# A change to a kernel

A Trainium2 kernel in Tile for eight cores. Each change is traced through the code before it is run; then its result is given, and at the end why.

## The inputs

From the reference program:

~~~python
D_MODEL = 1024
BATCH = 1
SEQ = 1024
DEPTH = 2
HEAD_DIM = 64
EPS = 1e-6
NEG_INF = -1e30
A_HEADS = 8
A_BRANCHES = ((128, 1), (512, 4), (2048, 16))
T5_BUCKETS = 32
T5_MAX_DIST = 1024
B_HEADS = 8
B_Q_RANK = 768
B_KV_RANK = 256
B_NOPE = 64
B_ROPE = 32
B_V = 64
ROPE_BASE = 10000.0
ATTN_BLOCK = 128
C_GROUPS = 8
C_GROUP_W = 64
C_CHUNK = 128
C_WIDTH = C_GROUPS * C_GROUP_W
D_HEADS = 8
GRID_W = 64
NA_ROWS = 8
NA_COLS = 16
FFN_HIDDEN = -(-8 * D_MODEL // (3 * 256)) * 256
A_WIDTH = A_HEADS * HEAD_DIM
D_WIDTH = D_HEADS * HEAD_DIM
EVEN_IN = 3 * A_WIDTH + B_Q_RANK + B_KV_RANK + B_ROPE
EVEN_MIX = A_WIDTH + B_HEADS * B_V
ODD_IN = 2 * C_WIDTH + 3 * D_WIDTH
ODD_MIX = C_WIDTH + D_WIDTH
N_EVEN = (DEPTH + 1) // 2
N_ODD = DEPTH // 2
kernel_name = 'hybrid_dilated_mla_gmlp_natten_encoder'
_drawn_inputs = setup_float32
def setup_float32(seed: int = 0) -> dict:
    key = jax.random.key(0)
    ks = jax.random.split(key, 20)
    def nrm(k, shape, scale):
        return jax.random.normal(k, shape, jnp.float32) * scale
    def gain(k, shape):
        return 1.0 + 0.05 * jax.random.normal(k, shape, jnp.float32)
    return {
        'x': nrm(ks[0], (BATCH, SEQ, D_MODEL), 1.0),
        't5_bias': nrm(ks[1], (T5_BUCKETS, A_HEADS), 0.2),
        'norm_mix': gain(ks[2], (DEPTH, D_MODEL)),
        'norm_ffn': gain(ks[3], (DEPTH, D_MODEL)),
        'ev_w_in': nrm(ks[4], (N_EVEN, D_MODEL, EVEN_IN), D_MODEL ** -0.5),
        'ev_q_gain': gain(ks[5], (N_EVEN, B_Q_RANK)),
        'ev_kv_gain': gain(ks[6], (N_EVEN, B_KV_RANK)),
        'ev_w_uq': nrm(ks[7], (N_EVEN, B_Q_RANK, B_HEADS * (B_NOPE + B_ROPE)), B_Q_RANK ** -0.5),
        'ev_w_ukv': nrm(ks[8], (N_EVEN, B_KV_RANK, B_HEADS * (B_NOPE + B_V)), B_KV_RANK ** -0.5),
        'ev_w_out': nrm(ks[9], (N_EVEN, EVEN_MIX, D_MODEL), EVEN_MIX ** -0.5),
        'od_w_in': nrm(ks[10], (N_ODD, D_MODEL, ODD_IN), D_MODEL ** -0.5),
        'od_v_gain': gain(ks[11], (N_ODD, C_WIDTH)),
        'od_w_s': nrm(ks[12], (N_ODD, C_GROUPS, C_CHUNK, C_CHUNK), C_CHUNK ** -0.5),
        'od_b_s': nrm(ks[13], (N_ODD, C_GROUPS, C_CHUNK), 0.1),
        'od_rpb': nrm(ks[14], (N_ODD, D_HEADS, 2 * NA_ROWS - 1, 2 * NA_COLS - 1), 0.2),
        'od_w_out': nrm(ks[15], (N_ODD, ODD_MIX, D_MODEL), ODD_MIX ** -0.5),
        'ffn_w_gu': nrm(ks[16], (DEPTH, D_MODEL, 2 * FFN_HIDDEN), D_MODEL ** -0.5),
        'ffn_w_down': nrm(ks[17], (DEPTH, FFN_HIDDEN, D_MODEL), FFN_HIDDEN ** -0.5),
        'final_gain': gain(ks[18], (D_MODEL,)),
    }
def setup_float32(seed=0):
    import zlib
    import numpy as np
    out = dict(_drawn_inputs(seed))
    spreads = {}
    factors = {'ev_q_gain': 8.0,
     'ev_kv_gain': 8.0,
     'od_v_gain': 42.95,
     'od_rpb': 46.394,
     't5_bias': 8.0,
     'norm_ffn': 5.379,
     'od_b_s': 21.325}
    for name, (base, spread) in spreads.items():
        noise = np.random.default_rng([zlib.crc32(name.encode()), seed]).standard_normal(out[name].shape)
        drawn = base * np.exp(spread * noise) if base else spread * noise
        out[name] = __import__('jax').numpy.asarray(drawn.astype(out[name].dtype))
    for name, factor in factors.items():
        out[name] = (out[name] * factor).astype(out[name].dtype)
    return out
def setup_inputs():
    return {k: jnp.asarray(v).astype(jnp.bfloat16) for k, v in setup_float32(0).items()}
~~~

## The kernel

This version passes the check below. Parts that the changes do not touch are left out, as marked.

~~~python
import math
import numpy as np
import ml_dtypes
import concourse.bass as bass
from concourse import mybir
BF = mybir.dt.bfloat16
F32 = mybir.dt.float32
HF = mybir.dt.float16
ACT = mybir.ActivationFunctionType
ALU = mybir.AluOpType
AX = mybir.AxisListType
ALL8 = ("core_a", "core_b", "hbm")
EPS = 1e-6
NEG = -1e30
G8 = [list(range(8))]
LNEXP = "natural_log_exp_and_others"
GELU = "gelu_apprx_tanh_and_others"
SILU = "silu_and_others"
def input_shard_spec():
    return {
        "x": (None, ALL8, None),
        "t5_bias": (None, ALL8),
        "od_rpb": (None, ALL8, None, None),
        "ffn_w_down": (None, ALL8, None),
    }
def _t5_bucket(rel):
    nb, max_exact = 16, 8
    n = np.abs(rel)
    large = max_exact + (np.log(np.maximum(n, 1) / max_exact) / math.log(1024 / max_exact) * (nb - max_exact)).astype(np.int64)
    large = np.minimum(large, nb - 1)
    return (rel > 0) * nb + np.where(n < max_exact, n, large)
def _bias_rows():
    w = np.arange(2048)
    out = np.zeros((34, 4096), np.float32)
    for part, off in ((0, w - 1023), (1, 1023 - w)):
        cnt = (np.abs(off) <= 64).astype(int) + ((off % 4 == 0) & (np.abs(off) <= 256)) + (off % 16 == 0)
        cnt = np.where(np.abs(off) <= 1023, cnt, 0)
        b = _t5_bucket(off)
        cols = part * 2048 + w
        out[b, cols] = 1.0
        lg = np.where(cnt > 0, np.log(np.maximum(cnt, 1)), NEG).astype(np.float32)
        hi = lg.astype(ml_dtypes.bfloat16).astype(np.float32)
        out[32, cols] = hi
        out[33, cols] = np.where(cnt > 0, lg - hi, 0.0)
    return out.astype(ml_dtypes.bfloat16)
def _na_masks():
    m = np.zeros((128, 6, 384), np.float32)
    kbs = (0, 8, 32)
    qbs = (0, 16, 48)
    for rh in range(2):
        for c in range(3):
            for p in range(128):
                qr, qc = rh * 8 + p // 16, qbs[c] + p % 16
                r0 = min(max(qr - 4, 0), 8)
                c0 = min(max(qc - 8, 0), 48)
                for kr in range(12):
                    row = kr + 4 * rh
                    for kc in range(32):
                        col = kbs[c] + kc
                        ok = r0 <= row < r0 + 8 and c0 <= col < c0 + 16
                        m[p, rh * 3 + c, kr * 32 + kc] = 0.0 if ok else NEG
    return m[::-1].copy().astype(ml_dtypes.bfloat16)
def _rope():
    pos = np.arange(1024, dtype=np.float32)
    inv = (1.0 / (np.float32(10000.0) ** (np.arange(0, 32, 2, dtype=np.float32) / np.float32(32)))).astype(np.float32)
    ang = pos[:, None] * inv[None, :]
    return np.concatenate([np.cos(ang), np.sin(ang)], 1).astype(np.float32)
def kernel(tc, ins, outs):
    nc = tc.nc
    out = outs[0]
    pid = nc.sync.partition_id()
    def dconst(arr, name):
        return nc.inline_tensor(arr, name=name)
    c_id = dconst(np.eye(128, dtype=np.float32).astype(ml_dtypes.bfloat16), "c_id")
    c_flip = dconst(np.eye(128, dtype=np.float32)[::-1].copy().astype(ml_dtypes.bfloat16), "c_flip")
    c_t5 = dconst(_bias_rows(), "c_t5")
    c_na = dconst(_na_masks(), "c_na")
    c_rope = dconst(_rope(), "c_rope")
    e8 = np.zeros((8, 512), np.float32)
    for g in range(8):
        e8[g, g * 64:(g + 1) * 64] = 1.0
    c_e8 = dconst(e8.astype(ml_dtypes.bfloat16), "c_e8")
    d_t5 = nc.dram_tensor("d_t5", [2, 2048], BF)
    d_rpb = nc.dram_tensor("d_rpb", [24, 64], BF)
    with tc.sbuf_pool(name="sb", bufs=1) as sb, tc.sbuf_pool(name="wk", bufs=2) as wk, \
            tc.psum_pool(name="ps", bufs=1) as ps:
        def big(nm):
            return ps.tile([128, 1024], F32, name=nm, tag="big", bufs=3)
        def sm(nm, dt=F32):
            return ps.tile([128, 512 if dt == F32 else 1024], dt, name=nm, tag="sm", bufs=2)
        chain = []
        SYNC = mybir.DependencyInfo(mybir.DependencyClass.Sync, mybir.DependencyReason.DATA)
        def bulk(out, in_, depth=3):
            d = nc.sync.dma_start(out=out, in_=in_)
            if len(chain) >= depth:
                tc.add_manual_dep(d.ins, chain[-depth].ins.name, SYNC, reason="weight stream window")
            chain.append(d)
        last_act, pend = [None], [None]
        ORDER = mybir.DependencyInfo(mybir.DependencyClass.NoSync, mybir.DependencyReason.DATA)
        def act_f(*a, **kw):
            i = nc.scalar.activation(*a, **kw)
            if pend[0] is not None:
                tc.add_manual_dep(i.ins, pend[0].ins.name, ORDER, reason="table set before use")
                pend[0] = None
            last_act[0] = i
            return i
        def set_act(name):
            i = nc.scalar.preload_act_table_set(name)
            if last_act[0] is not None:
                tc.add_manual_dep(i.ins, last_act[0].ins.name, ORDER, reason="table set after last use")
            pend[0] = i
        xs = sb.tile([128, 1024], BF, name="xs")
        nc.sync.dma_start(out=xs[:], in_=ins["x"][0])
        ident = sb.tile([128, 128], BF, name="ident")
        nc.sync.dma_start(out=ident[:], in_=c_id[:, :])
        identh = sb.tile([128, 128], HF, name="identh")
        nc.vector.tensor_copy(identh[:], ident[:])
        WIN = (0, 8, 24, 32)
        selw = sb.tile([128, 256], HF, name="selw")
        for w, ws in enumerate(WIN):
            nc.gpsimd.tensor_copy(selw[:, w * 64:(w + 1) * 64].rearrange("p (r c) -> p r c", r=2), ident[:].rearrange("p (r c) -> p r c", r=2)[:, :, ws:ws + 32])
        flip = sb.tile([128, 128], BF, name="flip")
        nc.sync.dma_start(out=flip[:], in_=c_flip[:, :])
        def bcast(ap, n, nm):
            t = sb.tile([128, n], BF, name=nm, tag="g%d" % max(n, 768), bufs=2 if n == 1024 else 1)
            nc.sync.dma_start(out=t[:], in_=ap.partition_broadcast(128))
            return t
        g_mix0 = bcast(ins["norm_mix"][0], 1024, "g_mix0")
        t5s = sb.tile([34, 1], BF, name="t5s")
        nc.vector.memset(t5s[:], 1.0)
        nc.sync.dma_start(out=t5s[0:32, :], in_=ins["t5_bias"][:, :])
        win = sb.tile([128, 8, 2592], BF, name="win", tag="win")
        w0 = ins["ev_w_in"][0].rearrange("(k p) n -> p k n", p=128)
        for k in range(4):
            bulk(win[:, k, 0:1536], w0[:, k, 0:1536])
        c5 = sb.tile([34, 4096], BF, name="c5", tag="wo")
        bulk(c5[:], c_t5[:, :])
        for k in range(4, 8):
            bulk(win[:, k, 0:1536], w0[:, k, 0:1536])
        for k in range(8):
            bulk(win[:, k, 1536:2592], w0[:, k, 1536:2592])
        g_q = bcast(ins["ev_q_gain"][0], 768, "g_q")
        g_kv = bcast(ins["ev_kv_gain"][0], 256, "g_kv")
        rope = sb.tile([128, 32], F32, name="rope")
        nc.sync.dma_start(out=rope[:], in_=c_rope[bass.ds(pid * 128, 128), :])
        wuq = sb.tile([128, 6, 768], BF, name="wuq", tag="t9")
        uqs = ins["ev_w_uq"][0].rearrange("(k p) n -> p k n", p=128)
        for k in range(0, 6, 2):
            bulk(wuq[:, k:k + 2, :], uqs[:, k:k + 2, :])
        wukv = sb.tile([128, 2, 1024], BF, name="wukv", tag="t4a")
        ukvs = ins["ev_w_ukv"][0].rearrange("(k p) n -> p k n", p=128)
        for k in range(2):
            bulk(wukv[:, k, :], ukvs[:, k, :])
        eps_t = sb.tile([128, 1], F32, name="eps_t")
        nc.vector.memset(eps_t[:], EPS)
        set_act(LNEXP)
        t5v = sb.tile([1, 4096], BF, name="t5v", tag="wg")
        for hb in range(4):
            p = big("t5p")
            for q in range(2):
                nc.tensor.matmul(p[0:1, q * 512:(q + 1) * 512], t5s[:], c5[:, (hb * 2 + q) * 512:(hb * 2 + q + 1) * 512], start=True, stop=True)
            if hb % 2:
                nc.scalar.copy(t5v[:, hb * 1024:(hb + 1) * 1024], p[0:1, :])
            else:
                nc.vector.tensor_copy(t5v[:, hb * 1024:(hb + 1) * 1024], p[0:1, :])
        nc.gpsimd.dma_start(out=d_t5[:, :].rearrange("a b -> (a b)").unsqueeze(0), in_=t5v[:])
        toep = []
        for i in range(2):
            t = sb.tile([128, 1920], BF, name=f"toep{i}", tag=f"toep{i}")
            nc.gpsimd.dma_start(out=t[:], in_=bass.AP(d_t5, i * 2048, [[1, 128], [1, 1920]]))
            toep.append(t)
        def rstd(src_parts, n, nm):
            acc = wk.tile([128, len(src_parts)], F32, name="rs_acc", tag="rs_acc", bufs=4)
            for i, s in enumerate(src_parts):
                junk = wk.tile([128, 1024], BF, name="junk", tag="junk", bufs=1)
                act_f(junk[:, 0:s.free_size()], s, ACT.Square, accum_out=acc[:, i:i + 1])
            if len(src_parts) > 1:
                nc.vector.tensor_add(acc[:, 0:1], acc[:, 0:1], acc[:, 1:2])
            r = wk.tile([128, 1], F32, name="rs_r", tag="rs_r", bufs=4)
            act_f(r[:], acc[:, 0:1], ACT.Ln, bias=eps_t[:], scale=1.0 / n)
            act_f(r[:], r[:], ACT.Exp, scale=-0.5)
            return r
        def transposes(src, nblk, dst, nm):
            p = sm("tr", src.dtype)
            idn = ident if src.dtype == BF else identh
            for k in range(nblk):
                nc.tensor.transpose(p[:, k * 128:(k + 1) * 128], src[:, k * 128:(k + 1) * 128], idn[:])
            d = dst.rearrange("p k t -> p (k t)")
            h = nblk * 64
            nc.vector.tensor_copy(d[:, 0:h], p[:, 0:h])
            nc.scalar.copy(d[:, h:2 * h], p[:, h:2 * h])
        def sq_acc(x, lo, hi, acc, i):
            junk = wk.tile([128, 1024], BF, name="junk", tag="junk", bufs=1)
            act_f(junk[:, lo:hi], x[:, lo:hi], ACT.Square, accum_out=acc[:, i:i + 1])
        def rstd_of(acc, n, parts):
            if parts > 1:
                tot = wk.tile([128, 1], F32, name="rs_t", tag="rs_t", bufs=4)
                nc.vector.tensor_reduce(tot[:], acc[:, 0:parts], axis=AX.X, op=ALU.add)
                acc = tot
            r = wk.tile([128, 1], F32, name="rs_r", tag="rs_r", bufs=4)
            act_f(r[:], acc[:, 0:1], ACT.Ln, bias=eps_t[:], scale=1.0 / n)
            act_f(r[:], r[:], ACT.Exp, scale=-0.5)
            return r
        def new_acc():
            return wk.tile([128, 4], F32, name="rs_acc4", tag="rs_acc4", bufs=2)
        def norm_T(xin, r, gain, pieces):
            h = wk.tile([128, 1024], HF, name="h", tag="h", bufs=1)
            p = sm("trn", HF)
            for q in range(2):
                s = slice(q * 512, q * 512 + 512)
                nc.vector.scalar_tensor_tensor(h[:, s], xin[:, s], r[:], gain[:, s], ALU.mult, ALU.mult)
                for k in range(q * 4, q * 4 + 4):
                    nc.tensor.transpose(p[:, k * 128:(k + 1) * 128], h[:, k * 128:(k + 1) * 128], identh[:])
                for j in (2 * q, 2 * q + 1):
                    d = pieces[j].rearrange("p k t -> p (k t)")
                    if j % 2:
                        nc.vector.tensor_copy(d, p[:, j * 256:(j + 1) * 256])
                    else:
                        nc.scalar.copy(d, p[:, j * 256:(j + 1) * 256])
        def new_hT(nm):
            return [wk.tile([128, 2, 128], HF, name=f"hT{j}", tag=f"hT{j}", bufs=1) for j in range(4)]
        def xchg(dst, src, **kw):
            with tc.collective(replica_groups=G8, shared_outs=[dst], sems=1) as cc:
                (recv,) = cc.sems
                inc = cc.remote_dma_broadcast_einops(dst, src, remote_sem=recv, **kw)
                cc.wait_inc(recv, inc, acquire=[dst])
        def a2a(dst, src):
            xchg(dst, src, rearrange="R p S f -> S p R f")
        def attn_max(at, hf):
            qT, kT, dk, bias = at["q"], at["k"], at["dk"], at["bias"]
            negm = wk.tile([128, 4], F32, name="negm", tag="negm", bufs=4)
            for ii in range(4):
                i = hf * 4 + ii
                s = big("S")
                for q in range(2):
                    c = slice(q * 512, q * 512 + 512)
                    nc.tensor.matmul(s[:, c], qT[0:dk, i * 128:(i + 1) * 128], kT[0:dk, c], start=True, stop=bias is None)
                    if bias is not None:
                        o = (7 - i) * 128 + q * 512
                        nc.tensor.matmul(s[:, c], flip[:], bias[0][:, o:o + 512], start=False, stop=True)
                nc.vector.tensor_reduce(negm[:, ii:ii + 1], s[:], axis=AX.X, op=ALU.max, negate=True)
            negb = wk.tile([128, 4], HF, name="negb", tag="negb", bufs=4)
            nc.vector.tensor_copy(negb[:], negm[:])
            p = sm("mrow")
            for i in range(4):
                nc.tensor.matmul(p[0:1, i * 128:(i + 1) * 128], negb[:, i:i + 1], ident[:], start=True, stop=True)
            nc.scalar.copy(qT[dk:dk + 1, hf * 512:(hf + 1) * 512], p[0:1, :])
        def normalize(po, o_lo, dst, src=lambda a: a):
            d_lo = 64 - o_lo
            rec = wk.tile([128, 512], F32, name="rec", tag="rec")
            act_f(rec[o_lo:o_lo + 64, :], po[d_lo:d_lo + 64, :], ACT.Ln)
            act_f(rec[o_lo:o_lo + 64, :], rec[o_lo:o_lo + 64, :], ACT.Exp, scale=-1.0)
            nc.vector.tensor_tensor(dst, src(po[o_lo:o_lo + 64, :]), src(rec[o_lo:o_lo + 64, :]), ALU.mult)
        def attn_out(at, hf, osend):
            qT, kT, dk, bias, vaug, o_lo = at["q"], at["k"], at["dk"], at["bias"], at["v"], at["o_lo"]
            po = sm("po")
            qs = slice(hf * 512, hf * 512 + 512)
            for jp in range(4):
                s = big("St")
                for jj in range(2):
                    j = jp * 2 + jj
                    c = slice(jj * 512, jj * 512 + 512)
                    nc.tensor.matmul(s[:, c], kT[0:dk + 1, j * 128:(j + 1) * 128], qT[0:dk + 1, qs], start=True, stop=bias is None)
                    if bias is not None:
                        o = (7 - j) * 128 + hf * 512
                        nc.tensor.matmul(s[:, c], flip[:], bias[1][:, o:o + 512], start=False, stop=True)
                pT = wk.tile([128, 1024], HF, name="pT", tag="pT", bufs=4)
                act_f(pT[:], s[:], ACT.Exp)
                for jj in range(2):
                    j = jp * 2 + jj
                    nc.tensor.matmul(po[:], vaug[:, j, :], pT[:, jj * 512:(jj + 1) * 512], start=j == 0, stop=j == 7)
            normalize(po, o_lo, osend[o_lo:o_lo + 64, qs])
        acc0 = new_acc()
        sq_acc(xs, 0, 1024, acc0, 0)
        hTp = new_hT("n0")
        norm_T(xs, rstd_of(acc0, 1024, 1), g_mix0, [t[:] for t in hTp])
        sA = sb.tile([128, 8, 192], HF, name="sA", tag="sA")
        pb = big("pA")
        pA = [pb[:, 0:512], pb[:, 512:1024], sm("pA2")[:]]
        for k in range(8):
            for c in range(3):
                nc.tensor.matmul(pA[c], hTp[k // 2][:, k % 2, :], win[:, k, c * 512:(c + 1) * 512], start=k == 0, stop=k == 7)
        for c in range(3):
            src = pA[c].rearrange("p (h f) -> p h f", h=8)
            if c == 0:
                nc.scalar.mul(sA[:, :, 0:64], src, 0.125)
            else:
                nc.vector.tensor_copy(sA[:, :, c * 64:(c + 1) * 64], src)
        rA = sb.tile([128, 8, 192], HF, name="rA", tag="rA")
        a2a(rA[:], sA[:])
        pb = big("pq")
        pq0, pq1, pkv = pb[:, 0:512], pb[:, 512:1024], sm("pkv")[:]
        for k in range(8):
            for p, lo, n in ((pkv, 2304, 288), (pq0, 1536, 384), (pq1, 1920, 384)):
                nc.tensor.matmul(p[:, 0:n], hTp[k // 2][:, k % 2, :], win[:, k, lo:lo + n], start=k == 0, stop=k == 7)
        cn = sb.tile([128, 1024], HF, name="cn", tag="t2c")
        rq = rstd([pq0[:, 0:384], pq1[:, 0:384]], 768, "rq")
        rkv = rstd([pkv[:, 0:256]], 256, "rkv")
        nc.vector.scalar_tensor_tensor(cn[:, 0:384], pq0[:, 0:384], rq[:], g_q[:, 0:384], ALU.mult, ALU.mult)
        nc.vector.scalar_tensor_tensor(cn[:, 384:768], pq1[:, 0:384], rq[:], g_q[:, 384:768], ALU.mult, ALU.mult)
        nc.vector.scalar_tensor_tensor(cn[:, 768:1024], pkv[:, 0:256], rkv[:], g_kv[:], ALU.mult, ALU.mult)
        kpe = sb.tile([128, 32], F32, name="kpe")
        nc.vector.tensor_copy(kpe[:], pkv[:, 256:288])
        cT = sb.tile([128, 8, 128], HF, name="cT", tag="t2d")
        transposes(cn[:], 8, cT[:], "cT")
        sM = sb.tile([128, 8, 256], HF, name="sM", tag="t4b")
        qtok = sb.tile([128, 8, 96], F32, name="qtok", tag="t3")
        SC = 96.0 ** -0.5
        for c in range(2):
            p = sm("pu")
            for k in range(6):
                nc.tensor.matmul(p[:, 0:384], cT[:, k, :], wuq[:, k, c * 384:(c + 1) * 384], start=k == 0, stop=k == 5)
            nc.scalar.mul(qtok[:, c * 4:(c + 1) * 4, :], p[:, 0:384].rearrange("p (h f) -> p h f", h=4), SC)
        for c in range(2):
            p = sm("pv")
            for k in range(2):
                nc.tensor.matmul(p[:], cT[:, 6 + k, :], wukv[:, k, c * 512:(c + 1) * 512], start=k == 0, stop=k == 1)
            src = p[:].rearrange("p (h f) -> p h f", h=4)
            nc.vector.tensor_copy(sM[:, c * 4:(c + 1) * 4, 96:160], src[:, :, 0:64])
            nc.vector.tensor_copy(sM[:, c * 4:(c + 1) * 4, 192:256], src[:, :, 64:128])
        cosb = rope[:, 0:16].unsqueeze(1).to_broadcast([128, 8, 16])
        sinb = rope[:, 16:32].unsqueeze(1).to_broadcast([128, 8, 16])
        t1 = sb.tile([128, 8, 16], F32, name="t1")
        t2 = sb.tile([128, 8, 16], F32, name="t2")
        nc.gpsimd.tensor_copy(sM[:, :, 0:64], qtok[:, :, 0:64])
        x1, x2 = qtok[:, :, 64:80], qtok[:, :, 80:96]
        nc.vector.tensor_mul(t1[:], x1, cosb)
        nc.vector.tensor_mul(t2[:], x2, sinb)
        nc.vector.tensor_sub(sM[:, :, 64:80], t1[:], t2[:])
        nc.vector.tensor_mul(t1[:], x1, sinb)
        nc.vector.tensor_mul(t2[:], x2, cosb)
        nc.vector.tensor_add(sM[:, :, 80:96], t1[:], t2[:])
        kr = sb.tile([128, 4, 16], F32, name="kr")
        kro = sb.tile([128, 32], HF, name="kro")
        k1, k2 = kpe[:, 0:16], kpe[:, 16:32]
        nc.vector.tensor_mul(kr[:, 0, :], k1, rope[:, 0:16])
        nc.vector.tensor_mul(kr[:, 1, :], k2, rope[:, 16:32])
        nc.vector.tensor_mul(kr[:, 2, :], k1, rope[:, 16:32])
        nc.vector.tensor_mul(kr[:, 3, :], k2, rope[:, 0:16])
        nc.vector.tensor_sub(kro[:, 0:16], kr[:, 0, :], kr[:, 1, :])
        nc.vector.tensor_add(kro[:, 16:32], kr[:, 2, :], kr[:, 3, :])
        nc.vector.tensor_copy(sM[:, :, 160:192], kro[:].unsqueeze(1).to_broadcast([128, 8, 32]))
        rM = sb.tile([128, 8, 256], HF, name="rM", tag="act")
        a2a(rM[:], sM[:])
        osend = sb.tile([128, 1024], HF, name="osend", tag="osend")
        mixT = sb.tile([128, 8, 128], HF, name="mixT", tag="t2e")
        def qk_heads(r, nm):
            qT = sb.tile([65, 1024], HF, name="qT_" + nm, tag="qT_a")
            kT = sb.tile([65, 1024], HF, name="kT_" + nm, tag="kT_a")
            nc.vector.memset(kT[64:65, :], 1.0)
            p = sm("trq", HF)
            for b in range(8):
                nc.tensor.transpose(p[:, b * 128:(b + 1) * 128], r[:, b, 0:128], identh[:])
            nc.vector.tensor_copy(qT[0:64, :], p[0:64, :])
            nc.scalar.copy(kT[0:64, :], p[64:128, :])
            return qT, kT
        qTa, kTa = qk_heads(rA, "l0")
        va = sb.tile([128, 8, 128], HF, name="va", tag="va")
        nc.vector.memset(va[:, :, 64:128], 1.0)
        nc.vector.tensor_copy(va[:, :, 0:64], rA[:, :, 128:192])
        atA = dict(q=qTa, k=kTa, dk=64, bias=toep, v=va, o_lo=0)
        attn_max(atA, 0)
        attn_max(atA, 1)
        attn_out(atA, 0, osend)
        qTm = sb.tile([97, 1024], HF, name="qTm", tag="t2a")
        kTm = sb.tile([97, 1024], HF, name="kTm", tag="t2b")
        nc.vector.memset(kTm[96:97, :], 1.0)
        p = sm("trm", HF)
        for b in range(8):
            nc.tensor.transpose(p[0:96, b * 128:(b + 1) * 128], rM[:, b, 0:96], identh[:])
        nc.vector.tensor_copy(qTm[0:96, :], p[0:96, :])
        p = sm("trm", HF)
        for b in range(8):
            nc.tensor.transpose(p[0:96, b * 128:(b + 1) * 128], rM[:, b, 96:192], identh[:])
        nc.scalar.copy(kTm[0:96, :], p[0:96, :])
        vm = sb.tile([128, 8, 128], HF, name="vm", tag="t2f")
        nc.vector.memset(vm[:, :, 0:64], 1.0)
        nc.vector.tensor_copy(vm[:, :, 64:128], rM[:, :, 192:256])
        atM = dict(q=qTm, k=kTm, dk=96, bias=None, v=vm, o_lo=64)
        attn_max(atM, 0)
        attn_out(atA, 1, osend)
        attn_max(atM, 1)
        attn_out(atM, 0, osend)
        attn_out(atM, 1, osend)
        a2a(mixT[:], osend[:].rearrange("p (s t) -> p s t", s=8))
        wo0 = sb.tile([128, 8, 1024], BF, name="wo0", tag="wo")
        wsrc = ins["ev_w_out"][0]
        for i in range(2):
            v4 = wsrc[i * 512:(i + 1) * 512, :].rearrange("(h p) d -> p h d", p=64)
            for h in range(0, 8, 4):
                bulk(wo0[i * 64:(i + 1) * 64, h:h + 4, :], v4[:, h:h + 4, :])
        def load_ffn(l):
            wg = sb.tile([128, 8, 704], BF, name=f"wg{l}", tag="wg")
            src = ins["ffn_w_gu"][l].rearrange("(k p) n -> p k n", p=128)
            for k in range(0, 8, 4):
                bulk(wg[:, k:k + 4, 0:352], src[:, k:k + 4, bass.ds(pid * 352, 352)])
                bulk(wg[:, k:k + 4, 352:704], src[:, k:k + 4, bass.ds(pid * 352 + 2816, 352)])
            wd = sb.tile([128, 3, 1024], BF, name=f"wd{l}", tag="wd")
# ... lines 399 to 405 left out
        x1t = sb.tile([128, 1024], F32, name="x1t", tag="xres", bufs=2)
# ... lines 407 to 414 left out
        def ffn(xin, acc, w, nm):
# ... lines 416 to 419 left out
            hall = [sb.tile([128, 8, 256], HF, name=f"hall{j}_" + nm, tag=f"hall{j}") for j in range(4)]
            with tc.collective(replica_groups=G8, shared_outs=[t[:] for t in hall], sems=4) as cc:
                incs = [cc.remote_dma_broadcast_einops(hall[j][:], hTs[j][:].rearrange("p k t -> p (k t)"), remote_sem=cc.sems[j], repeat="R p f -> S p R f") for j in range(4)]
                for j in range(4):
                    cc.wait_inc(cc.sems[j], incs[j], acquire=[hall[j][:]])
            hv = [t[:].rearrange("p r (k t) -> p r k t", k=2) for t in hall]
            act = sb.tile([128, 3, 1024], HF, name="act_" + nm, tag="act")
            def gu_mm(p, m, half, k):
                mw = 128 if m < 2 else 96
                for o, off in ((0, 0), (512, 352)):
                    nc.tensor.matmul(p[0:mw, o:o + 512].rearrange("p (r t) -> p r t", r=4), wg[:, k, off + m * 128:off + m * 128 + mw], hv[k // 2][:, half * 4:(half + 1) * 4, k % 2, :], start=k == 0, stop=k == 7)
            def gu_act(p, m, half):
                mw = 128 if m < 2 else 96
                sg = wk.tile([128, 512], HF, name="sg", tag="pT", bufs=4)
                act_f(sg[0:mw, :], p[0:mw, 0:512], ACT.Silu)
                nc.vector.tensor_tensor(act[0:mw, m, half * 512:(half + 1) * 512], p[0:mw, 512:1024], sg[0:mw, :], ALU.mult)
# ... lines 436 to 448 left out
            part = [sb.tile([128, 8, 256], HF, name=f"part{j}_" + nm, tag=f"part{j}") for j in range(4)]
            pin = [sb.tile([128, 8, 256], HF, name=f"pin{j}_" + nm, tag=f"hall{j}") for j in range(4)]
# ... lines 451 to 463 left out
            with tc.collective(replica_groups=G8, shared_outs=[t[:] for t in pin], sems=4) as cc:
                incs = [cc.remote_dma_broadcast_einops(pin[j][:], part[j][:], remote_sem=cc.sems[j], rearrange="R p S f -> S p R f") for j in range(4)]
                for j in range(4):
                    cc.wait_inc(cc.sems[j], incs[j], acquire=[pin[j][:]])
            xo = sb.tile([128, 1024], F32, name="xo_" + nm, tag="xres", bufs=2)
            acc2 = new_acc()
# ... lines 470 to 477 left out
        x2, acc2 = ffn(x1t, acc1, ffw0, "f0")
        g_mix1 = bcast(ins["norm_mix"][1], 1024, "g_mix1")
        win1 = sb.tile([128, 8, 2592], BF, name="win1", tag="win")
        w1 = ins["od_w_in"][0].rearrange("(k p) n -> p k n", p=128)
        for lo, hi in ((1024, 2560), (0, 1024)):
# ... lines 483 to 485 left out
        wsr = sb.tile([128, 8, 128], BF, name="wsr", tag="t2c")
        nc.sync.dma_start(out=wsr[:], in_=ins["od_w_s"][0].rearrange("g i j -> i g j"))
        bs = sb.tile([8, 128], BF, name="bs")
        nc.sync.dma_start(out=bs[:], in_=ins["od_b_s"][0])
        e8t = sb.tile([8, 512], BF, name="e8t")
        nc.sync.dma_start(out=e8t[:], in_=c_e8[:, :])
        namask = sb.tile([128, 6, 384], BF, name="namask", tag="toep1")
        nc.sync.dma_start(out=namask[:], in_=c_na[:, :, :])
        rp = sb.tile([24, 64], BF, name="rp")
# ... lines 495 to 497 left out
        nat = sb.tile([128, 16, 48], BF, name="nat", tag="t3")
        for qr in range(8):
            nc.sync.dma_start(out=nat[qr * 16:(qr + 1) * 16, :, :], in_=bass.AP(d_rpb, qr * 64, [[1, 16], [64, 16], [1, 48]]))
        nbias = sb.tile([128, 6, 384], BF, name="nbias", tag="toep0")
# ... lines 502 to 507 left out
        wsT = sb.tile([128, 8, 128], BF, name="wsT", tag="t2d")
        transposes(wsr[:].rearrange("p g j -> p (g j)"), 8, wsT[:], "wsT")
        wo1c = sb.tile([128, 4, 1024], BF, name="wo1c", tag="t9")
# ... lines 511 to 513 left out
        wo1d = sb.tile([64, 8, 1024], BF, name="wo1d", tag="wo")
# ... lines 515 to 521 left out
        sD = sb.tile([128, 8, 192], HF, name="sD", tag="sA")
        pb = big("pD")
# ... lines 524 to 530 left out
        rD = sb.tile([128, 8, 192], HF, name="rD", tag="rA")
        a2a(rD[:], sD[:])
        u = sb.tile([128, 512], HF, name="u", tag="va")
        v = sb.tile([128, 512], F32, name="v", tag="t2e")
# ... lines 535 to 540 left out
        st = sb.tile([128, 6], F32, name="st")
        mv = sb.tile([128, 2], F32, name="mv")
        nc.vector.bn_stats(st[:], v[:])
        nc.vector.bn_aggr(mv[:], st[:])
        rv = sb.tile([128, 1], F32, name="rv")
        act_f(rv[:], mv[:, 1:2], ACT.Ln, bias=eps_t[:])
        act_f(rv[:], rv[:], ACT.Exp, scale=-0.5)
        qTd = sb.tile([65, 1024], HF, name="qTd", tag="qT_a")
        kTd = sb.tile([65, 2048], HF, name="kTd", tag="t4b")
        nc.gpsimd.memset(kTd[64:65, :], 1.0)
        vda = sb.tile([128, 16, 128], HF, name="vda", tag="t4a")
# ... lines 552 to 561 left out
        pv = big("vwin")
# ... lines 563 to 568 left out
        CT = (0, 1, 1, 2)
        negm = sb.tile([128, 8], F32, name="negmD")
        negb = sb.tile([128, 8], HF, name="negbD")
        dsend = sb.tile([64, 1024], HF, name="dsend", tag="t2a")
# ... lines 573 to 589 left out
        vn = sb.tile([128, 512], HF, name="vn", tag="t2f")
# ... lines 591 to 595 left out
        cmix = sb.tile([128, 512], HF, name="cmix", tag="kT_a")
        nc.vector.tensor_tensor(cmix[:], p[:], u[:], ALU.mult)
        cmT = sb.tile([128, 4, 128], HF, name="cmT")
        transposes(cmix[:], 4, cmT[:], "cmT")
        for rh in range(2):
            po = sm("poD")
            for cp in range(2):
# ... lines 603 to 611 left out
                pT = wk.tile([128, 1024], HF, name="pTD", tag="pT", bufs=4)
# ... lines 613 to 621 left out
        dT = sb.tile([64, 8, 128], HF, name="dT", tag="t2b")
        a2a(dT[:], dsend[:].rearrange("p (s t) -> p s t", s=8))
        x3 = sb.tile([128, 1024], F32, name="x3", tag="xres", bufs=2)
# ... lines 625 to 637 left out
        y = [wk.tile([128, 256], BF, name=f"y{j}", tag=f"hT{j}", bufs=1) for j in range(4)]
        yall = [sb.tile([128, 8, 256], BF, name=f"yall{j}", tag=f"part{j}") for j in range(4)]
# ... lines 640 to 642 left out
        with tc.collective(replica_groups=G8, shared_outs=[t[:] for t in yall], sems=4) as cc:
            incs = [cc.remote_dma_broadcast_einops(yall[j][:], y[j][:], remote_sem=cc.sems[j], repeat="R p f -> S p R f") for j in range(4)]
            for j in range(4):
                cc.wait_inc(cc.sems[j], incs[j], acquire=[yall[j][:]])
        ov = out[0].rearrange("(r p) d -> p r d", p=128)
        for j in range(4):
            nc.sync.dma_start(out=ov[:, :, j * 256:(j + 1) * 256], in_=yall[j][:])
~~~

## The check

Each version is built for the chip and then run in the instruction-level simulator with its race detector on. The run must end, and the outputs must be finite and agree with the reference within bounds. A version can fail by a data race, a semaphore race, a deadlock, NaN or inf, wrong values, a read of memory that it has not written, or a refusal by the build. The simulator fills memory that was never written with NaN and refuses most reads of bytes that still belong to an earlier tile. Tile gives a tile its slot at its first write; tiles of one tag take their slots in the order in which the code first writes them, while other ready work may be reordered; a deadlock over slots is found when the kernel is built.

## Change 1, to the kernel above

~~~diff
--- before.py
+++ after.py
@@ -65,6 +65,10 @@
     inv = (1.0 / (np.float32(10000.0) ** (np.arange(0, 32, 2, dtype=np.float32) / np.float32(32)))).astype(np.float32)
     ang = pos[:, None] * inv[None, :]
     return np.concatenate([np.cos(ang), np.sin(ang)], 1).astype(np.float32)
+def _rope_t():
+    t = _rope().T * np.float32(96.0 ** -0.5)
+    cos, sin = t[0:16], t[16:32]
+    return np.ascontiguousarray(np.concatenate([cos, cos, -sin, sin], 0)).astype(np.float32)
 def kernel(tc, ins, outs):
     nc = tc.nc
     out = outs[0]
@@ -76,6 +80,7 @@
     c_t5 = dconst(_bias_rows(), "c_t5")
     c_na = dconst(_na_masks(), "c_na")
     c_rope = dconst(_rope(), "c_rope")
+    c_ropet = dconst(_rope_t(), "c_ropet")
     e8 = np.zeros((8, 512), np.float32)
     for g in range(8):
         e8[g, g * 64:(g + 1) * 64] = 1.0
@@ -125,32 +130,29 @@
             t = sb.tile([128, n], BF, name=nm, tag="g%d" % max(n, 768), bufs=2 if n == 1024 else 1)
             nc.sync.dma_start(out=t[:], in_=ap.partition_broadcast(128))
             return t
-        g_mix0 = bcast(ins["norm_mix"][0], 1024, "g_mix0")
+        c5 = sb.tile([34, 4096], BF, name="c5", tag="wo")
+        nc.sync.dma_start(out=c5[:], in_=c_t5[:, :])
         t5s = sb.tile([34, 1], BF, name="t5s")
         nc.vector.memset(t5s[:], 1.0)
         nc.sync.dma_start(out=t5s[0:32, :], in_=ins["t5_bias"][:, :])
-        win = sb.tile([128, 8, 2592], BF, name="win", tag="win")
+        g_mix0 = bcast(ins["norm_mix"][0], 1024, "g_mix0")
+        cw = sb.tile([128, 8, 1056], BF, name="cw", tag="win")
         w0 = ins["ev_w_in"][0].rearrange("(k p) n -> p k n", p=128)
-        for k in range(4):
-            bulk(win[:, k, 0:1536], w0[:, k, 0:1536])
-        c5 = sb.tile([34, 4096], BF, name="c5", tag="wo")
-        bulk(c5[:], c_t5[:, :])
-        for k in range(4, 8):
-            bulk(win[:, k, 0:1536], w0[:, k, 0:1536])
         for k in range(8):
-            bulk(win[:, k, 1536:2592], w0[:, k, 1536:2592])
+            bulk(cw[:, k, :], w0[:, k, 1536:2592])
+        wA = sb.tile([128, 8, 192], BF, name="wA", tag="sA")
+        for i in range(3):
+            bulk(wA[:, :, i * 64:(i + 1) * 64], w0[:, :, bass.ds(pid * 64 + i * 512, 64)])
         g_q = bcast(ins["ev_q_gain"][0], 768, "g_q")
         g_kv = bcast(ins["ev_kv_gain"][0], 256, "g_kv")
         rope = sb.tile([128, 32], F32, name="rope")
         nc.sync.dma_start(out=rope[:], in_=c_rope[bass.ds(pid * 128, 128), :])
-        wuq = sb.tile([128, 6, 768], BF, name="wuq", tag="t9")
-        uqs = ins["ev_w_uq"][0].rearrange("(k p) n -> p k n", p=128)
-        for k in range(0, 6, 2):
-            bulk(wuq[:, k:k + 2, :], uqs[:, k:k + 2, :])
-        wukv = sb.tile([128, 2, 1024], BF, name="wukv", tag="t4a")
-        ukvs = ins["ev_w_ukv"][0].rearrange("(k p) n -> p k n", p=128)
-        for k in range(2):
-            bulk(wukv[:, k, :], ukvs[:, k, :])
+        wq = sb.tile([128, 6, 128], BF, name="wq", tag="t2c")
+        bulk(wq[:, :, 0:96], ins["ev_w_uq"][0].rearrange("(k p) n -> p k n", p=128)[:, :, bass.ds(pid * 96, 96)])
+        wkv = sb.tile([128, 2, 128], BF, name="wkv", tag="wkv")
+        bulk(wkv[:], ins["ev_w_ukv"][0].rearrange("(k p) n -> p k n", p=128)[:, :, bass.ds(pid * 128, 128)])
+        ropet = sb.tile([128, 1024], F32, name="ropet", tag="t9")
+        bulk(ropet[64:128, :], c_ropet[:, :])
         eps_t = sb.tile([128, 1], F32, name="eps_t")
         nc.vector.memset(eps_t[:], EPS)
         set_act(LNEXP)
@@ -169,6 +171,17 @@
             t = sb.tile([128, 1920], BF, name=f"toep{i}", tag=f"toep{i}")
             nc.gpsimd.dma_start(out=t[:], in_=bass.AP(d_t5, i * 2048, [[1, 128], [1, 1920]]))
             toep.append(t)
+        toepn = sb.tile([128, 1920], BF, name="toepn", tag="act")
+        def flip_toep():
+            for lo, hi in ((0, 1024), (1024, 1920)):
+                p = big("tfl")
+                for o in range(lo, hi, 512):
+                    n = min(512, hi - o)
+                    nc.tensor.matmul(p[:, o - lo:o - lo + n], flip[:], toep[0][:, o:o + n], start=True, stop=True)
+                if lo:
+                    nc.scalar.copy(toepn[:, lo:hi], p[:, 0:hi - lo])
+                else:
+                    nc.vector.tensor_copy(toepn[:, lo:hi], p[:, 0:hi - lo])
         def rstd(src_parts, n, nm):
             acc = wk.tile([128, len(src_parts)], F32, name="rs_acc", tag="rs_acc", bufs=4)
             for i, s in enumerate(src_parts):
@@ -226,21 +239,26 @@
                 cc.wait_inc(recv, inc, acquire=[dst])
         def a2a(dst, src):
             xchg(dst, src, rearrange="R p S f -> S p R f")
-        def attn_max(at, hf):
+        def attn_s(at, hf):
             qT, kT, dk, bias = at["q"], at["k"], at["dk"], at["bias"]
-            negm = wk.tile([128, 4], F32, name="negm", tag="negm", bufs=4)
+            mx = wk.tile([128, 4], F32, name="mx", tag="mx", bufs=4)
             for ii in range(4):
                 i = hf * 4 + ii
                 s = big("S")
                 for q in range(2):
                     c = slice(q * 512, q * 512 + 512)
-                    nc.tensor.matmul(s[:, c], qT[0:dk, i * 128:(i + 1) * 128], kT[0:dk, c], start=True, stop=bias is None)
-                    if bias is not None:
-                        o = (7 - i) * 128 + q * 512
-                        nc.tensor.matmul(s[:, c], flip[:], bias[0][:, o:o + 512], start=False, stop=True)
-                nc.vector.tensor_reduce(negm[:, ii:ii + 1], s[:], axis=AX.X, op=ALU.max, negate=True)
+                    nc.tensor.matmul(s[:, c], qT[0:dk, i * 128:(i + 1) * 128], kT[0:dk, c], start=True, stop=True)
+                if bias is not None:
+                    junk = wk.tile([128, 1024], HF, name="sjunk", tag="sjunk", bufs=1)
+                    o = (7 - i) * 128
+                    nc.vector.tensor_tensor_reduce(junk[:], s[:], bias[0][:, o:o + 1024], 1.0, -3e38, ALU.add, ALU.max, mx[:, ii:ii + 1])
+                else:
+                    nc.vector.tensor_reduce(mx[:, ii:ii + 1], s[:], axis=AX.X, op=ALU.max)
+            return mx
+        def attn_m(at, hf, mx):
+            qT, dk = at["q"], at["dk"]
             negb = wk.tile([128, 4], HF, name="negb", tag="negb", bufs=4)
-            nc.vector.tensor_copy(negb[:], negm[:])
+            nc.vector.tensor_scalar(negb[:], mx[:], -1.0, None, ALU.mult)
             p = sm("mrow")
             for i in range(4):
                 nc.tensor.matmul(p[0:1, i * 128:(i + 1) * 128], negb[:, i:i + 1], ident[:], start=True, stop=True)
@@ -274,62 +292,25 @@
         sq_acc(xs, 0, 1024, acc0, 0)
         hTp = new_hT("n0")
         norm_T(xs, rstd_of(acc0, 1024, 1), g_mix0, [t[:] for t in hTp])
-        sA = sb.tile([128, 8, 192], HF, name="sA", tag="sA")
-        pb = big("pA")
-        pA = [pb[:, 0:512], pb[:, 512:1024], sm("pA2")[:]]
-        for k in range(8):
-            for c in range(3):
-                nc.tensor.matmul(pA[c], hTp[k // 2][:, k % 2, :], win[:, k, c * 512:(c + 1) * 512], start=k == 0, stop=k == 7)
-        for c in range(3):
-            src = pA[c].rearrange("p (h f) -> p h f", h=8)
-            if c == 0:
-                nc.scalar.mul(sA[:, :, 0:64], src, 0.125)
-            else:
-                nc.vector.tensor_copy(sA[:, :, c * 64:(c + 1) * 64], src)
-        rA = sb.tile([128, 8, 192], HF, name="rA", tag="rA")
-        a2a(rA[:], sA[:])
+        hal0 = [sb.tile([128, 8, 256], HF, name=f"hal0_{j}", tag=f"hall{j}") for j in range(4)]
+        with tc.collective(replica_groups=G8, shared_outs=[t[:] for t in hal0], sems=4) as cc:
+            incs = [cc.remote_dma_broadcast_einops(hal0[j][:], hTp[j][:].rearrange("p k t -> p (k t)"), remote_sem=cc.sems[j], repeat="R p f -> S p R f") for j in range(4)]
+            for j in range(4):
+                cc.wait_inc(cc.sems[j], incs[j], acquire=[hal0[j][:]])
+        h0v = [t[:].rearrange("p r (k t) -> p r k t", k=2) for t in hal0]
         pb = big("pq")
         pq0, pq1, pkv = pb[:, 0:512], pb[:, 512:1024], sm("pkv")[:]
         for k in range(8):
-            for p, lo, n in ((pkv, 2304, 288), (pq0, 1536, 384), (pq1, 1920, 384)):
-                nc.tensor.matmul(p[:, 0:n], hTp[k // 2][:, k % 2, :], win[:, k, lo:lo + n], start=k == 0, stop=k == 7)
-        cn = sb.tile([128, 1024], HF, name="cn", tag="t2c")
+            for p, lo, n in ((pkv, 768, 288), (pq0, 0, 384), (pq1, 384, 384)):
+                nc.tensor.matmul(p[:, 0:n], hTp[k // 2][:, k % 2, :], cw[:, k, lo:lo + n], start=k == 0, stop=k == 7)
+        cn = sb.tile([128, 1024], HF, name="cn", tag="cn")
+        rkv = rstd([pkv[:, 0:256]], 256, "rkv")
         rq = rstd([pq0[:, 0:384], pq1[:, 0:384]], 768, "rq")
-        rkv = rstd([pkv[:, 0:256]], 256, "rkv")
+        kpe = sb.tile([128, 32], F32, name="kpe")
+        nc.vector.tensor_copy(kpe[:], pkv[:, 256:288])
+        nc.vector.scalar_tensor_tensor(cn[:, 768:1024], pkv[:, 0:256], rkv[:], g_kv[:], ALU.mult, ALU.mult)
         nc.vector.scalar_tensor_tensor(cn[:, 0:384], pq0[:, 0:384], rq[:], g_q[:, 0:384], ALU.mult, ALU.mult)
         nc.vector.scalar_tensor_tensor(cn[:, 384:768], pq1[:, 0:384], rq[:], g_q[:, 384:768], ALU.mult, ALU.mult)
-        nc.vector.scalar_tensor_tensor(cn[:, 768:1024], pkv[:, 0:256], rkv[:], g_kv[:], ALU.mult, ALU.mult)
-        kpe = sb.tile([128, 32], F32, name="kpe")
-        nc.vector.tensor_copy(kpe[:], pkv[:, 256:288])
-        cT = sb.tile([128, 8, 128], HF, name="cT", tag="t2d")
-        transposes(cn[:], 8, cT[:], "cT")
-        sM = sb.tile([128, 8, 256], HF, name="sM", tag="t4b")
-        qtok = sb.tile([128, 8, 96], F32, name="qtok", tag="t3")
-        SC = 96.0 ** -0.5
-        for c in range(2):
-            p = sm("pu")
-            for k in range(6):
-                nc.tensor.matmul(p[:, 0:384], cT[:, k, :], wuq[:, k, c * 384:(c + 1) * 384], start=k == 0, stop=k == 5)
-            nc.scalar.mul(qtok[:, c * 4:(c + 1) * 4, :], p[:, 0:384].rearrange("p (h f) -> p h f", h=4), SC)
-        for c in range(2):
-            p = sm("pv")
-            for k in range(2):
-                nc.tensor.matmul(p[:], cT[:, 6 + k, :], wukv[:, k, c * 512:(c + 1) * 512], start=k == 0, stop=k == 1)
-            src = p[:].rearrange("p (h f) -> p h f", h=4)
-            nc.vector.tensor_copy(sM[:, c * 4:(c + 1) * 4, 96:160], src[:, :, 0:64])
-            nc.vector.tensor_copy(sM[:, c * 4:(c + 1) * 4, 192:256], src[:, :, 64:128])
-        cosb = rope[:, 0:16].unsqueeze(1).to_broadcast([128, 8, 16])
-        sinb = rope[:, 16:32].unsqueeze(1).to_broadcast([128, 8, 16])
-        t1 = sb.tile([128, 8, 16], F32, name="t1")
-        t2 = sb.tile([128, 8, 16], F32, name="t2")
-        nc.gpsimd.tensor_copy(sM[:, :, 0:64], qtok[:, :, 0:64])
-        x1, x2 = qtok[:, :, 64:80], qtok[:, :, 80:96]
-        nc.vector.tensor_mul(t1[:], x1, cosb)
-        nc.vector.tensor_mul(t2[:], x2, sinb)
-        nc.vector.tensor_sub(sM[:, :, 64:80], t1[:], t2[:])
-        nc.vector.tensor_mul(t1[:], x1, sinb)
-        nc.vector.tensor_mul(t2[:], x2, cosb)
-        nc.vector.tensor_add(sM[:, :, 80:96], t1[:], t2[:])
         kr = sb.tile([128, 4, 16], F32, name="kr")
         kro = sb.tile([128, 32], HF, name="kro")
         k1, k2 = kpe[:, 0:16], kpe[:, 16:32]
@@ -339,48 +320,80 @@
         nc.vector.tensor_mul(kr[:, 3, :], k2, rope[:, 0:16])
         nc.vector.tensor_sub(kro[:, 0:16], kr[:, 0, :], kr[:, 1, :])
         nc.vector.tensor_add(kro[:, 16:32], kr[:, 2, :], kr[:, 3, :])
-        nc.vector.tensor_copy(sM[:, :, 160:192], kro[:].unsqueeze(1).to_broadcast([128, 8, 32]))
-        rM = sb.tile([128, 8, 256], HF, name="rM", tag="act")
-        a2a(rM[:], sM[:])
+        cT = sb.tile([128, 8, 128], HF, name="cT", tag="t2d")
+        transposes(cn[:], 8, cT[:], "cT")
+        kpT = sb.tile([96, 128], HF, name="kpT")
+        p = sm("trk", HF)
+        nc.tensor.transpose(p[0:32, 0:128], kro[:], identh[:])
+        nc.vector.tensor_copy(kpT[64:96, :], p[0:32, 0:128])
+        qTm = sb.tile([97, 1024], HF, name="qTm", tag="t2a")
+        kTm = sb.tile([97, 1024], HF, name="kTm", tag="t2b")
+        cal = [sb.tile([128, 8, 256], HF, name=f"cal{j}", tag=f"part{j}") for j in range(4)]
+        kpd = kTm[64:96, :].rearrange("p (r t) -> p r t", r=8)
+        with tc.collective(replica_groups=G8, shared_outs=[t[:] for t in cal] + [kpd], sems=5) as cc:
+            incs = [cc.remote_dma_broadcast_einops(cal[j][:], cT[:, 2 * j:2 * j + 2, :].rearrange("p k t -> p (k t)"), remote_sem=cc.sems[j], repeat="R p f -> S p R f") for j in range(4)]
+            incs.append(cc.remote_dma_broadcast_einops(kpd, kpT[64:96, :], remote_sem=cc.sems[4], repeat="R p f -> S p R f"))
+            for j in range(4):
+                cc.wait_inc(cc.sems[j], incs[j], acquire=[cal[j][:]])
+            cc.wait_inc(cc.sems[4], incs[4], acquire=[kpd])
+        cv = [t[:].rearrange("p r (k t) -> p r k t", k=2) for t in cal]
+        nc.vector.tensor_copy(wq[:, :, 96:112], wq[:, :, 80:96])
+        nc.vector.tensor_copy(wq[:, :, 112:128], wq[:, :, 64:80])
         osend = sb.tile([128, 1024], HF, name="osend", tag="osend")
         mixT = sb.tile([128, 8, 128], HF, name="mixT", tag="t2e")
-        def qk_heads(r, nm):
-            qT = sb.tile([65, 1024], HF, name="qT_" + nm, tag="qT_a")
-            kT = sb.tile([65, 1024], HF, name="kT_" + nm, tag="kT_a")
-            nc.vector.memset(kT[64:65, :], 1.0)
-            p = sm("trq", HF)
-            for b in range(8):
-                nc.tensor.transpose(p[:, b * 128:(b + 1) * 128], r[:, b, 0:128], identh[:])
-            nc.vector.tensor_copy(qT[0:64, :], p[0:64, :])
-            nc.scalar.copy(kT[0:64, :], p[64:128, :])
-            return qT, kT
-        qTa, kTa = qk_heads(rA, "l0")
+        flip_toep()
+        qTa = sb.tile([65, 1024], HF, name="qTa", tag="qT_a")
+        kTa = sb.tile([65, 1024], HF, name="kTa", tag="kT_a")
+        nc.vector.memset(kTa[64:65, :], 1.0)
         va = sb.tile([128, 8, 128], HF, name="va", tag="va")
         nc.vector.memset(va[:, :, 64:128], 1.0)
-        nc.vector.tensor_copy(va[:, :, 0:64], rA[:, :, 128:192])
-        atA = dict(q=qTa, k=kTa, dk=64, bias=toep, v=va, o_lo=0)
-        attn_max(atA, 0)
-        attn_max(atA, 1)
-        attn_out(atA, 0, osend)
-        qTm = sb.tile([97, 1024], HF, name="qTm", tag="t2a")
-        kTm = sb.tile([97, 1024], HF, name="kTm", tag="t2b")
-        nc.vector.memset(kTm[96:97, :], 1.0)
-        p = sm("trm", HF)
-        for b in range(8):
-            nc.tensor.transpose(p[0:96, b * 128:(b + 1) * 128], rM[:, b, 0:96], identh[:])
-        nc.vector.tensor_copy(qTm[0:96, :], p[0:96, :])
-        p = sm("trm", HF)
-        for b in range(8):
-            nc.tensor.transpose(p[0:96, b * 128:(b + 1) * 128], rM[:, b, 96:192], identh[:])
-        nc.scalar.copy(kTm[0:96, :], p[0:96, :])
+        pA = big("pA")
+        for k in range(8):
+            for hf in range(2):
+                nc.tensor.matmul(pA[:, hf * 512:(hf + 1) * 512].rearrange("p (r t) -> p r t", r=4), wA[:, k, 0:128], h0v[k // 2][:, hf * 4:(hf + 1) * 4, k % 2, :], start=k == 0, stop=k == 7)
+        nc.scalar.mul(qTa[0:64, :], pA[0:64, :], 0.125)
+        nc.vector.tensor_copy(kTa[0:64, :], pA[64:128, :])
+        atA = dict(q=qTa, k=kTa, dk=64, bias=(toepn, toep[1]), v=va, o_lo=0)
+        pV = sm("pV")
+        for r in range(8):
+            for k in range(8):
+                nc.tensor.matmul(pV[:, r * 64:(r + 1) * 64], h0v[k // 2][:, r, k % 2, :], wA[:, k, 128:192], start=k == 0, stop=k == 7)
+        nc.scalar.copy(va[:, :, 0:64], pV[:].rearrange("p (r f) -> p r f", r=8))
+        mA0 = attn_s(atA, 0)
         vm = sb.tile([128, 8, 128], HF, name="vm", tag="t2f")
         nc.vector.memset(vm[:, :, 0:64], 1.0)
-        nc.vector.tensor_copy(vm[:, :, 64:128], rM[:, :, 192:256])
+        nc.vector.memset(kTm[96:97, :], 1.0)
+        pM = big("pM")
+        for k in range(6):
+            for hf in range(2):
+                nc.tensor.matmul(pM[:, hf * 512:(hf + 1) * 512].rearrange("p (r t) -> p r t", r=4), wq[:, k, :], cv[k // 2][:, hf * 4:(hf + 1) * 4, k % 2, :], start=k == 0, stop=k == 5)
+        nc.scalar.mul(qTm[0:64, :], pM[0:64, :], 96.0 ** -0.5)
+        t1 = sb.tile([96, 1024], HF, name="t1", tag="t4a")
+        t2 = sb.tile([96, 1024], HF, name="t2", tag="t4b")
+        nc.vector.tensor_tensor(t1[64:96, :], pM[64:96, :], ropet[64:96, :], ALU.mult)
+        nc.vector.tensor_tensor(t2[64:96, :], pM[96:128, :], ropet[96:128, :], ALU.mult)
+        nc.vector.tensor_tensor(qTm[64:96, :], t1[64:96, :], t2[64:96, :], ALU.add)
+        mA1 = attn_s(atA, 1)
+        attn_m(atA, 0, mA0)
+        pK = big("pK")
+        for hf in range(2):
+            for k in range(2):
+                nc.tensor.matmul(pK[0:64, hf * 512:(hf + 1) * 512].rearrange("p (r t) -> p r t", r=4), wkv[:, k, 0:64], cv[3][:, hf * 4:(hf + 1) * 4, k, :], start=k == 0, stop=k == 1)
+        nc.scalar.copy(kTm[0:64, :], pK[0:64, :])
+        pV = sm("pVm")
+        for r in range(8):
+            for k in range(2):
+                nc.tensor.matmul(pV[:, r * 64:(r + 1) * 64], cv[3][:, r, k, :], wkv[:, k, 64:128], start=k == 0, stop=k == 1)
+        nc.scalar.copy(vm[:, :, 64:128], pV[:].rearrange("p (r f) -> p r f", r=8))
         atM = dict(q=qTm, k=kTm, dk=96, bias=None, v=vm, o_lo=64)
-        attn_max(atM, 0)
+        attn_out(atA, 0, osend)
+        attn_m(atA, 1, mA1)
+        mM0 = attn_s(atM, 0)
         attn_out(atA, 1, osend)
-        attn_max(atM, 1)
+        attn_m(atM, 0, mM0)
+        mM1 = attn_s(atM, 1)
         attn_out(atM, 0, osend)
+        attn_m(atM, 1, mM1)
         attn_out(atM, 1, osend)
         a2a(mixT[:], osend[:].rearrange("p (s t) -> p s t", s=8))
         wo0 = sb.tile([128, 8, 1024], BF, name="wo0", tag="wo")
~~~

### Trace

**Step 1, the diff by hunk.**
- `_rope_t` and `c_ropet`: a new constant [64, 1024] F32.
- Loads: `c5` (tag wo) moves first. `cw` (tag win) holds columns 1536 to 2591. `wA` takes tag sA, `wq` t2c, `wkv` its own tag, `ropet` t9. `win`, `wuq` and `wukv` go.
- `toepn` (tag act) and `flip_toep`, which uses two big PSUM tiles.
- `attn_max` splits into `attn_s` (`tensor_tensor_reduce`, new tags mx and sjunk) and `attn_m`.
- The all-to-alls of `sA` and `sM` become broadcasts: `hal0` (hall0..3, 4 semaphores), then `cal` (part0..3) plus `kpd`, a view of `kTm` (5 semaphores).
- Low-rank part: kv is normalised before q; `cn` gets its own tag.
- Head projections pA, pV, pM, pK, pVm; rope is done on transposed data; the attention order is interleaved.

**Step 2, weight slices.** `w0[:, :, bass.ds(pid * 64 + i * 512, 64)]`: for pid 0 the starts are 0, 512 and 1024; for pid 7 they are 448, 960 and 1472, ending at 1536. These are q, k and v of head pid, the head that `sA[:, h]` used to send to rank h. `wq` starts at pid*96 and ends at 768; `wkv` starts at pid*128 and ends at 1024. `cw` is re-based: 768 replaces 2304, 0 replaces 1536, 384 replaces 1920. The indices hold.

**Step 3, rope on partitions.** Are rows and signs right? `_rope_t` gives rows cos, cos, -sin, sin, loaded to `ropet[64:128, :]`. `wq[:, :, 96:112]` copies x2 (80:96) and 112:128 copies x1 (64:80). Then `qTm[64:80]` = x1 cos − x2 sin and `qTm[80:96]` = x2 cos + x1 sin, with 96^-0.5 inside the table. Rows 0:64 get the same factor through `nc.scalar.mul`. Each product pairs one PSUM input with one SBUF input, both starting at 64 or both at 96; the add has two SBUF inputs, both at 64. The Trainium skill (VectorE, on two inputs from different quadrants) names no hazard for equal quadrants, and PSUM supplies one tensor input only. Closed.

**Step 4, first broadcast and projections.** `hal0[j]` has [128, 8, 256], the shape of `hall` in ffn, and the senders `hTp[j]` are written by `norm_T`. Each part has its own semaphore, wait and acquire. pA writes two 512-column groups, one per bank, k = 0 with start and k = 7 with stop; they do not clear each other. pV has eight groups in one bank, r = 0, 4 and 7 at columns 0, 256 and 448, each finished before the next starts. The Trainium skill's PSUM page says `first_mm` clears bits, not data, so the finished columns stay. `va[:, r, 0:64]` receives token r*128+p, the row that `vaug[:, j, :]` needs.

**Step 5, second broadcast.** `kpT[64:96, :]` is written from `p[0:32, 0:128]` before it is sent; rows 0:64 are never read. `kpd` is `kTm[64:96]` viewed as 8 × 128, 32 partitions on each side. Other writers of `kTm` touch 96:97 and 0:64, so the bytes do not meet. `cal[3]` carries blocks 6 and 7, the kv part; `cal[0..2]` carry the six q blocks, matching `cv[k // 2]` and `k % 2`. Five increments meet five waits.

**Step 6, slot order with kv first.** Tag: `"g%d" % max(n, 768)`, bufs 1 for n other than 1024. So `g_q` (768) and `g_kv` (256) share one slot, g768. `g_kv` can be loaded only after both `g_q` readers, `cn[:, 0:384]` and `cn[:, 384:768]`. The code now puts `cn[:, 768:1024]`, which needs `g_kv`, ahead of them. Does this close a circle? The q writes need pq0, pq1, rq and `g_q`, none of which depends on `g_kv`, and they write other columns of `cn`. Ready work may be reordered, so they can go first on VectorE, release the slot, and let the `g_kv` load run. A circle forms only if the slot of `cn` is tied to the code's first write. The printed lines do not settle that, so it remains a possible build deadlock, not a certain one.

**Step 7, other tags.** mx has four tiles for bufs 4. In sm the order is pV, mrow, pVm, po, mrow and so on; each is evacuated without a later sm tile. sA goes from `wA` to `sD`, act from `toepn` to ffn's `act`, part from `cal` to `part`: the earlier readers come before the later writers. SBUF growth is small (cn, sjunk, wkv and kpT up; t3, t9 and the old t1, t2 down).

**Step 8, `toepn`.** `flip_toep` writes columns 0:1024 and 1024:1920; the last chunk is 1536:1920, 384 wide. The flip multiplies by one 1.0 per row, so bf16 values pass unchanged, -1e30 included (the zero products with it are finite). `attn_s` reads `bias[0][:, o:o + 1024]`: i = 0 gives 896:1920, i = 4 gives 384:1408, i = 7 gives 0:1024. In range.

**Step 9, the elementwise output of `tensor_tensor_reduce`.** `junk` is `wk.tile([128, 1024], HF, name="sjunk"`. It receives `s + bias` before the max. What range has the bias? `_bias_rows` gives `NEG` where `cnt` is 0: off = 65 is beyond 64, is not a multiple of 4 and not of 16, so cnt = 0. For i = 0 and query row 0, key 65 has exactly that offset. Through `c5` rows 32 and 33 the value becomes -1e30 in `t5v`, `toep[0]` and `toepn`, all bf16, which can hold it. The score beside it is of ordinary size, so the sum is about -1e30. The Trainium skill's VectorE page gives fp32 compute, so the sum is finite inside; the write converts it to fp16, whose largest finite magnitude is 65504. The stored element is -inf.

Could the maximum hide this? `mx` is F32 and takes the diagonal, which has cnt = 3 and is finite, so the accumulated value is right and `junk` is never read. But the infinity is written to memory by an instruction, in the first `attn_s(atA, 0)`, on each core, on each schedule.

**Step 10, does the previous path have such a value in fp16?** `attn_max` added the bias in PSUM, F32, and reduced straight to `negm`; `attn_out` makes fp16 only after Exp, where -1e30 becomes 0. The toep tiles are bf16. So the printed A path of the passing version creates no infinity. For M the bias is None and no `sjunk` is used.

**Step 11, `attn_m`.** `negb` is -mx in fp16, the same row as before, and `qT[dk:dk + 1]` is written before `attn_out` reads it. Nothing new.

**Step 12, weighing.** Slices, rope, broadcasts and PSUM groups close. The shared g768 slot is a possible deadlock and would be met at build, but the q writes look free to go first. The fp16 `sjunk` overflows to -inf on every schedule. The final outputs would stay finite, so a pass remains open if only outputs are examined; with infinities on the way counted, the run stops in the first `attn_s`. The forecast is a non-finite value on the way.

Verdict before the run: it produces NaN or inf (chance of passing: 25 in 100).

### Result

The version passed the check.

## Why change 1 passed

A near version was refused by the build:

~~~text
ValueError: Not enough space for pool "wk" with 20.6875 kb per partition, max_allocated=0 in MemoryType.SB. There was 17.4375 kb per partition left
Pool allocated at kernel.py:108
~~~

From that version to this one:

~~~diff
--- before.py
+++ after.py
@@ -172,5 +172,5 @@
             nc.gpsimd.dma_start(out=t[:], in_=bass.AP(d_t5, i * 2048, [[1, 128], [1, 1920]]))
             toep.append(t)
-        toepn = sb.tile([128, 1920], BF, name="toepn", tag="toepn")
+        toepn = sb.tile([128, 1920], BF, name="toepn", tag="act")
         def flip_toep():
             for lo, hi in ((0, 1024), (1024, 1920)):
~~~

The tightest place is SBUF space. `toepn` is 1920 bf16 columns, 3840 bytes (3.75 KiB) per partition. The near version gave it its own tag and was refused: `wk` needed 20.6875 KiB and 17.4375 KiB was left, 3.25 KiB short. This version differs in one line, `tag="act"`. Tiles of one tag share slots sized to the largest tile. `act` already holds ffn's `act`, [128, 3, 1024] HF, 6144 bytes, so `toepn` costs nothing there. That leaves 17.4375 + 3.75 = 21.1875 KiB for `wk`, a margin of 0.5 KiB. The refusal comes from the message; the sharing rule is Tile's.

The shared slot is also safe in time. This change removes its earlier user, `rM`. `toepn` is written by `flip_toep` and last read in `attn_s(atA, 1)`. ffn's `act` is written only after attention has passed through `osend` and `a2a(mixT[:], ...)`, so the handover is possible in order.

The result also shows that the infinity forecast for `sjunk` did not fail the check. `junk` is never read, `mx` is F32 and takes a finite maximum, and the stated requirement is that the outputs be finite. Whether the fp16 write really stored -inf is not shown.

On a chip. No chip run of this version is shown, and a pass in the simulator leaves that open.

The trace in hindsight. Step 12 went wrong. Step 9, whose stored -inf is neither shown nor refuted, traced -1e30 into `junk`, an HF tile, and itself noted that `junk` is never read; step 12 then assumed that an unread infinity fails the run. The check as printed says that "the outputs must be finite and agree with the reference", and `mx[:, ii:ii + 1]` carries only the finite maximum onward.

Step 6 left a deadlock over `g768` open. It closes in the code: `cn` is the only tile of its tag, and the two q writes do not need `g_kv`, so they may run first and release the slot. The version built.

Step 7 called the growth small without a sum. `cn` (2048 bytes), `wkv` (512) and `kpT` (256) rise; t9 (1024), t3 (1536) and the old `t1`, `t2` (1024) fall, so `sb` loses 768 bytes, while `sjunk` adds 2048 to `wk`: 1280 bytes net. Step 7 did name the handover of `act`, but not that a tag of its own for `toepn` would not fit.

To carry over. When a change adds a scratch output that no later instruction reads, follow the reduced value to the outputs before forecasting a non-finite failure. When it adds a table to a nearly full SBUF, check whether its tag reuses a slot that is already large enough and whose next writer comes after the table's last read.
